# A change to a kernel

A Trainium2 kernel in raw Bass. Each change is traced through the code before it is run; then its result is given, and at the end why.

## The inputs

From the reference program:

~~~python
D_MODEL = 1024
BATCH = 1
SEQ = 256
DEPTH = 2
N_EVEN = (DEPTH + 1) // 2
N_ODD = DEPTH // 2
RMS_EPS = 1e-6
GDN_HEADS = 4
GDN_DK = 128
GDN_DV = 128
GDN_CONV = 4
GDN_CHUNK = 64
GDN_QK = GDN_HEADS * GDN_DK
GDN_VD = GDN_HEADS * GDN_DV
GDN_SPLITS = (GDN_QK, GDN_QK, GDN_VD, GDN_VD, GDN_HEADS, GDN_HEADS)
GDN_COLS = sum(GDN_SPLITS)
RWKV_HEADS = 8
RWKV_HEAD = 64
RWKV_DIM = RWKV_HEADS * RWKV_HEAD
DECAY_LORA = 32
AAA_LORA = 32
MV_LORA = 32
GATE_LORA = 96
RWKV_LN_EPS = 64e-5
RWKV_SPLITS = (RWKV_DIM, RWKV_DIM, RWKV_DIM, DECAY_LORA, AAA_LORA, GATE_LORA)
RWKV_COLS = sum(RWKV_SPLITS)
EV_COLS = GDN_COLS + RWKV_COLS
MIX_WIDTH_EVEN = GDN_VD + RWKV_DIM
DIL_PATTERNS = ((128, 1), (512, 4), (2048, 16))
N_DIL_GROUPS = len(DIL_PATTERNS)
DIL_HEADS = 8
DIL_HEAD_DIM = 64
DIL_WIDTH = DIL_HEADS * DIL_HEAD_DIM
DIL_QKV = N_DIL_GROUPS * DIL_WIDTH
OD_COLS = 3 * DIL_QKV
ATT_BLOCK = 128
ROPE_THETA = 10000.0
N_GROUPS = 4
EXPERTS_PER_GROUP = 4
EXPERT_FF = 256
~~~

The reference program's inputs, by name, type and shape:

~~~text
x: float32 [1, 256, 1024]
positions: int32 [1, 256]
ev_norm: float32 [1, 1024]
ev_w_in: float32 [1, 1024, 3752]
rwkv_vres_down: float32 [0, 1024, 32]
ev_w_out: float32 [1, 1024, 1024]
gdn_conv_w: float32 [1, 4, 1536]
gdn_A_log: float32 [1, 4]
gdn_dt_bias: float32 [1, 4]
gdn_norm: float32 [1, 128]
rwkv_mu: float32 [1, 1696]
rwkv_w0: float32 [1, 512]
rwkv_w2: float32 [1, 32, 512]
rwkv_a0: float32 [1, 512]
rwkv_a2: float32 [1, 32, 512]
rwkv_g2: float32 [1, 96, 512]
rwkv_k_k: float32 [1, 512]
rwkv_k_a: float32 [1, 512]
rwkv_r_k: float32 [1, 8, 64]
rwkv_ln_w: float32 [1, 512]
rwkv_ln_b: float32 [1, 512]
rwkv_vres_mu: float32 [0, 32]
rwkv_v0: float32 [0, 512]
rwkv_v2: float32 [0, 32, 512]
od_norm: float32 [1, 1024]
od_w_in: float32 [1, 1024, 4608]
od_w_out: float32 [1, 512, 1024]
ffn_norm: float32 [2, 1024]
moe_w_group: float32 [2, 1024, 4]
moe_w_expert: float32 [2, 4, 1024, 4]
moe_w1: float32 [2, 16, 1024, 256]
moe_w3: float32 [2, 16, 1024, 256]
moe_w2: float32 [2, 16, 256, 1024]
final_norm: float32 [1024]
~~~

## The kernel

This version passes the check below. Parts that the changes do not touch are left out, as marked.

~~~python
from contextlib import ExitStack
import numpy as np
import concourse.bass as bass
from concourse import mybir
P = 128
F32 = mybir.dt.float32
F32R = mybir.dt.float32r
I32 = mybir.dt.int32
U32 = mybir.dt.uint32
ALU = mybir.AluOpType
ACT = mybir.ActivationFunctionType
AX = mybir.AxisListType
ADD, SUB, MUL, MAX, EQ = ALU.add, ALU.subtract, ALU.mult, ALU.max, ALU.is_equal
# ... lines 14 to 16 left out
NT = S // P
KC = D // P
RMS_EPS = 1e-6
GH, GD = 4, 128
CONV = 4
RH, RD = 8, 64
RT = RH * RD // P
LORA_W, LORA_A, LORA_G = 32, 32, 96
LN_EPS = 64e-5
# ... lines 26 to 31 left out
AB = 3
# ... lines 33 to 68 left out
class PsumPlan:
# ... lines 70 to 80 left out
    def add(self, name, reader):
        assert name not in self.index, name
        self.index[name] = len(self.jobs)
        self.jobs.append((name, reader, self.first, self.first_bank, self.norm))
# ... lines 85 to 87 left out
    def made(self, name):
        return self.index[name] + 1
    def emptied(self, name):
        n = self.index[name]
        reader = self.jobs[n][1]
        return self.sems[reader], sum(1 for job in self.jobs[:n + 1] if job[1] == reader)
# ... lines 94 to 100 left out
class Stream:
    SLOTS = 3
    def __init__(self, plan):
        self.plan = plan
# ... lines 105 to 107 left out
    def add(self, loads, release, low_by):
        self.units.append((loads, release))
        self.low_by.append(low_by)
# ... lines 111 to 123 left out
        return self.sems["made"], self.plan.made(release)
def trunk(nc, x, positions, ev_norm, ev_w_in, ev_w_out, gdn_conv_w, gdn_A_log, gdn_dt_bias, gdn_norm, rwkv_mu,
# ... lines 126 to 132 left out
    def sem(name):
        return ctx.enter_context(nc.semaphore(name))
    consts = sb("consts", [P, const_mats.shape[1]])
    def const(name):
        a, w = CP[name]
        return consts[:, a:a + w]
# ... lines 139 to 176 left out
    KQ = w_(18432, 2048).rearrange("p (h c s n) -> p h c s n", h=GH, c=2, s=2)
    GM = w_(20480, 2048).rearrange("p (q s n) -> p q s n", s=2, n=P)
    zr = w_(22528, 1024).rearrange("p (t n) -> p t n", t=NT)
    UG = w_(23552, 1024).rearrange("p (q n) -> p q n", n=P)
    kbT = w_(24576, 1024).rearrange("p (s n) -> p s n", s=2)
# ... lines 182 to 184 left out
    gvrow = hn[:, 1, :].rearrange("p (t n) -> p t n", t=NT)
# ... lines 186 to 189 left out
    convv = w_(6706, 1024).rearrange("p (t n) -> p t n", t=4)
# ... lines 191 to 193 left out
    conv_out = [KQ[:, :, :, 0, :], KQ[:, :, :, 1, :], convv.rearrange("p h (c n) -> p h c n", c=2)]
# ... lines 195 to 198 left out
    vnew = w_(17920, 512)
    r1 = w_(26112, 512)
    state_g = w_(26624, 512).rearrange("p (h n) -> p h n", h=GH)
    tmpd = w_(27136, 512)
    ycat = w_(8192, 2048).rearrange("p (t n) -> p t n", t=NT)
# ... lines 204 to 217 left out
    sm = {}
    at = GC0 = 0
    for name, n in (("ssq", 2), ("rstd", 2), ("ab", 16), ("beta", 8), ("gx", 8), ("ga", 8), ("gg", 8), ("gc", 8),
                    ("glast", 8), ("egc", 8), ("kd", 8), ("fs", 4), ("bonus", 16), ("stat", 8), ("var", 24),
# ... lines 222 to 224 left out
        sm[name] = small[:, at:at + n]
# ... lines 226 to 231 left out
    made, act_read, dve_read = sem("made"), sem("act_read"), sem("dve_read")
    s_act, s_dve, s_pool = sem("act_steps"), sem("dve_steps"), sem("pool_steps")
    d_const, d_x, d_par, d_small, d_mask = sem("d_const"), sem("d_x"), sem("d_par"), sem("d_small"), sem("d_mask")
    d_gains = sem("d_gains")
    d_fin, d_out = sem("d_fin"), sem("d_out")
    landed = [sem(f"landed{b}") for b in range(Stream.SLOTS)]
    high, low_pool, low_dve, used = sem("high"), sem("low_pool"), sem("low_dve"), sem("used")
    first_sums = sem("first_sums")
    d_late, half_done = sem("d_late"), sem("half_done")
    ones_set, pads_set, m4_zero = sem("ones_set"), sem("pads_set"), sem("m4_zero")
    router_split_h, router_split = sem("router_split_h"), sem("router_split")
    rms_ready, hn_ready = sem("rms_ready"), sem("hn_ready")
    mixl_ready, lorain_ready, sgate_ready = sem("mixl_ready"), sem("lorain_ready"), sem("sgate_ready")
    kksq_ready, rkr_ready, cols_ready, decay_in, decay_out = (sem("kksq_ready"), sem("rkr_ready"), sem("cols_ready"),
                                                               sem("decay_in"), sem("decay_out"))
    fv_ready, convv_ready, conv_done, silu_in, silu_exp = (sem("fv_ready"), sem("convv_ready"), sem("conv_done"),
                                                           sem("silu_in"), sem("silu_exp"))
    conv_silu, rden_ready, beta_done = sem("conv_silu"), sem("rden_ready"), sem("beta_done")
    gsq_ready, kq_ready = sem("gsq_ready"), sem("kq_ready")
    gate_in, gate_exp, g_ready, ug_ready, dt_in, dt_exp, gc_exp = (sem("gate_in"), sem("gate_exp"), sem("g_ready"),
                                                                   sem("ug_ready"), sem("dt_in"), sem("dt_exp"),
                                                                   sem("gc_exp"))
    one_head, terms_ready = sem("one_head"), sem("terms_ready")
    var_ready, deviation_ready = sem("var_ready"), sem("deviation_ready")
    r1_ready, z_exp, ycat_ready = sem("r1_ready"), sem("z_exp"), sem("ycat_ready")
    x_ready = sem("x_ready")
    route_in, route_exp, gates_ready = sem("route_in"), sem("route_exp"), sem("gates_ready")
    kknorm_done, kqnorm_done, gT_high, gT_low = sem("kknorm_done"), sem("kqnorm_done"), sem("gT_high"), sem("gT_low")
    columns_low = sem("columns_low")
    h_made, silu_done, g_made, gT_made, gT_copied, y_made = (sem("h_made"), sem("silu_done"), sem("g_made"),
                                                             sem("gT_made"), sem("gT_copied"), sem("y_made"))
    q_zeros = sem("q_zeros")
    trig_in, trig_done, rope_ready, roped = sem("trig_in"), sem("trig_done"), sem("rope_ready"), sem("roped")
    scores_ready, probs_ready, out_ready = sem("scores_ready"), sem("probs_ready"), sem("out_ready")
    plan = PsumPlan({"act": act_read, "dve": dve_read})
    def plan_norm(tag):
        for n in range(4):
            plan.add(f"{tag}nt{n}", "dve")
    def plan_router(tag):
        plan.segment(6, norm=4)
        plan.add(f"{tag}rt", "dve")
        plan.add(f"{tag}rl", "dve")
# ... lines 274 to 276 left out
        FORM += [("m", q) for q in (2 * k, 2 * k + 1) if k < 8]
        FORM += [("i0", k - 1)] if k else []
    INV0 = [(l, g) for l in range(1, LEVELS) for g in range(6)]
    plan.add("params", "dve")
    plan_norm("a")
    for n, e in (("loraA", "act"), ("loraB", "act"), ("ab", "act"), ("k0", "act"), ("k1", "act"),
                 ("wz0", "act"), ("wz1", "act"), ("az0", "act"), ("az1", "act"),
                 ("r0", "act"), ("r1", "act"), ("ss0", "act"), ("ss1", "act"), ("v0", "act"), ("v1", "act"),
# ... lines 285 to 294 stand in the diff
        if n == 0:
            plan.add(f"i1_{l}_{g}", "dve")
        if n + 1 < len(INV0):
            l1, g1 = INV0[n + 1]
            plan.add(f"i1_{l1}_{g1}", "dve")
        plan.add(f"i2_{l}_{g}", "dve")
        plan.add(f"i3_{l}_{g}", "dve")
    for n, e in (("w0", "act"), ("gz0", "dve"), ("u0", "act"), ("gs1", "act"), ("st", "dve"), ("y0", "act"),
                 ("gp1", "dve"), ("go0", "act"), ("w1", "act"), ("gz1", "dve"), ("u1", "act"), ("go1", "act"),
                 ("gos", "dve"), ("y1", "act"), ("lg0", "dve"), ("lg1", "dve")):
        plan.add(n, e)
    for n in range(4):
        plan.add(f"yt{n}", "dve")
    for t in range(NT):
        for half in range(2):
            plan.add(f"op{t}{half}", "dve")
# ... lines 311 to 313 left out
    for s in range(9):
        for t in range(NT):
            plan.add(f"s{s}{t}", "dve" if s < 6 else "act")
        if 1 <= s <= 6:
            for t in range(NT):
                plan.add(f"qt{s - 1}{t}", "act")
    HT_ = [(h, t) for h in range(AH) for t in range(NT)]
    def plan_scores(h, t):
        plan.add(f"sc{h}{t}a", "dve")
        if t:
            plan.add(f"sc{h}{t}b", "dve")
    for n in range(-AB, len(HT_)):
        if n + AB < len(HT_):
            plan_scores(*HT_[n + AB])
        if 0 <= n + 1 < len(HT_):
            h, t = HT_[n + 1]
            plan.add(f"pt{h}{t}a", "act")
            if t:
                plan.add(f"pt{h}{t}b", "act")
        if n >= 0:
            plan.add("pv%d%d" % HT_[n], "act")
    for n in range(2):
        plan.add(f"at{n}", "dve")
    for t in range(NT):
        for half in range(2):
            plan.add(f"ao{t}{half}", "dve")
# ... lines 340 to 348 left out
    def unit_cols(loads, release, low_by):
        stream.add([(("cols", a, n), src) for a, n, src in loads], release, low_by)
# ... lines 351 to 353 left out
    def add_strip(src, c0, last, low_by, pool_first=0):
        for j in range(4):
            stream.add([(("chunks", 0, 512), src[:, 2 * j:2 * j + 2, c0:c0 + 512])], last if j == 3 else "used",
                       "pool" if j < pool_first else low_by)
    def add_rows(src, n, last, low_by):
        for c in range(n):
            stream.add([(("row", 0, D), src[:, c, :])], last if c == n - 1 else "used", low_by)
    def hidden_loads(layer, e, u):
        return [(("chunks", FF * k, FF), expert(w, layer, e).rearrange("(p c) f -> p c f", c=KC)[:, 2 * u:2 * u + 2, :])
                for k, w in enumerate((moe_w1, moe_w3))]
# ... lines 364 to 367 left out
    def add_moe(layer):
        first = len(stream.units)
        for e in range(NE + 1):
            if e < NE:
                for u in range(4):
                    stream.add(hidden_loads(layer, e, u), "h_made" if u == 3 else "used",
                               "pool" if e == 0 and u < Stream.SLOTS else "dve")
            if e:
                for k in range(2):
                    stream.add(down_load(layer, e - 1, k), "y_made" if k else "used", "dve")
# ... lines 378 to 407 left out
    def _(sp):
# ... lines 409 to 411 left out
        for n, src in enumerate((ev_norm[0], ffn_norm[0], od_norm[0], ffn_norm[1])):
            sp.dma_start(gains[:, n, :], src.rearrange("(p c) -> p c", c=KC)).then_inc(d_gains, 16)
# ... lines 414 to 422 left out
        for r, src, n in rows:
            sp.dma_start(prow[r:r + n, :], src).then_inc(d_par, 16)
        sp.dma_start(prow[P_MUL:P_MUL + 1, 0:64], rwkv_mu[:, 1536:1600]).then_inc(d_par, 16)
        sp.dma_start(prow[P_MUL + 1:P_MUL + 2, 0:96], rwkv_mu[:, 1600:1696]).then_inc(d_par, 16)
        def load(g, loads=None, i=None, per_round=None):
# ... lines 428 to 431 left out
            for (kind, a, n), src in loads:
                dst = view(raw, g, kind)
                dst = dst[:, a:a + n] if kind == "row" else dst[:, :, a:a + n]
                sp.dma_start(dst, src).then_inc(landed[stream.slot(g)], 16)
# ... lines 436 to 448 left out
        for dst, src in small_dmas:
            sp.dma_start(dst, src, allow_slow_non_contiguous=True).then_inc(d_small, 16)
# ... lines 451 to 453 left out
        for dst, src in ((lnw, rwkv_ln_w[0].partition_broadcast(P).rearrange("p (h n) -> p h n", h=4)),
                         (lnb, rwkv_ln_b[0].partition_broadcast(P).rearrange("p (h n) -> p h n", h=4)),
                         (g2sb, rwkv_g2[0].rearrange("p (h n) -> p h n", h=4))):
            sp.dma_start(dst, src).then_inc(d_late, 16)
# ... lines 458 to 480 left out
    def _(pool):
# ... lines 482 to 501 left out
        pool.wait_ge(made, plan.made("gvt1"))
        nc.gpsimd.memset(w_(6656, 1536), 0.0).then_inc(m4_zero, 1)
        steps = [0]
        def step(ins):
            steps[0] += 1
            ins.then_inc(s_pool, 1)
            pool.wait_ge(s_pool, steps[0])
        pool.wait_ge(*plan.emptied("z1"))
        pool.wait_ge(d_small, 16 * SMALL_DMAS)
        pool.wait_ge(*plan.emptied("bon"))
        pool.wait_ge(*plan.emptied("vt1"))
        pool.wait_ge(made, plan.made("m15"))
        pool.wait_ge(d_late, 48)
        for t in range(NT):
            zh = zr[:, t, :].rearrange("p (h n) -> p h n", h=GH)
            step(nc.gpsimd.tensor_tensor(zh, zh, gnw[:, :].unsqueeze(1).broadcast_to([P, GH, GD]), MUL))
            step(nc.gpsimd.tensor_tensor(vb[:, t, :].rearrange("p (h n) -> p h n", h=RH),
                                         vrow[:, t, :].rearrange("p (h n) -> p h n", h=RH),
                                         sm["bonus"][:, 8 * t:8 * t + 8].unsqueeze(2).broadcast_to([P, RH, RD]), MUL))
            vh = vb[:, t, :].rearrange("p (h n) -> p h n", h=4)
            nc.gpsimd.tensor_tensor(vh, vh, lnb, ADD).then_inc(terms_ready, 1)
        for g in range(U_EVO + Stream.SLOTS, MOE[0] + Stream.SLOTS):
            low_part(g)
        for g in range(U_OD, U_OD + Stream.SLOTS):
            low_part(g)
        pool.wait_ge(made, plan.made("cnt3"))
        nc.gpsimd.memset(qkT[:, 0:12, :], 0.0).then_inc(q_zeros, 1)
        nc.gpsimd.memset(w_(26496, 4 * S), 0.0).then_inc(q_zeros, 1)
        nc.gpsimd.memset(hn[:, :, :], 0.0).then_inc(q_zeros, 1)
        for s in range(6):
            for t in range(NT):
                n = NT * s + t
                pool.wait_ge(rope_ready, n + 1)
                nc.gpsimd.tensor_tensor(qkv[:, t, 512 * s:512 * s + 512], rtmp[:, n % 2, 0, 0:512],
                                        rtmp[:, n % 2, 1, 0:512], ADD).then_inc(roped, 1)
# ... lines 537 to 539 left out
    def _(act):
        steps = [0]
        def step(ins):
            steps[0] += 1
            ins.then_inc(s_act, 1)
            act.wait_ge(s_act, steps[0])
        def take(name):
            act.wait_ge(made, plan.made(name))
            return psum[:, plan.bank(name), :]
        def load_sqrt():
            step(nc.scalar.activation(sm["unused"], eps6[:, 0:1], ACT.Sqrt))
        def norm_squares(k):
            load_sqrt()
            for t in range(NT):
                act.wait_ge(*((d_x, 16 * NT) if k == 0 else (x_ready, NT * (k - 1) + t + 1)))
                ssq, rstd = sm["ssq"][:, t:t + 1], sm["rstd"][:, t:t + 1]
                step(nc.scalar.activation(hn[:, t, :], X[:, t, :], ACT.Square, accum_out=ssq))
                nc.scalar.activation(rstd, ssq, ACT.Sqrt, scale=1.0 / D, bias=eps6[:, 0:1]).then_inc(rms_ready, 1)
# ... lines 558 to 562 left out
        def high_part(g, i=None, rounds=(6, 6)):
# ... lines 564 to 568 left out
            nc.scalar.copy(wh[:, stream.slot(g), :], raw[:, stream.slot(g), :]).then_inc(high, 1)
        def columns_high(tag, k):
            if k == 0:
                act.wait_ge(d_gains, 16 * 4)
            for n in range(4):
                b_ = take(f"{tag}nt{n}")
                for j in range(2):
                    c = 2 * n + j
                    ins = nc.scalar.activation(hTh[:, c, :], b_[:, 256 * j:256 * j + 256], ACT.Copy,
                                               scale=gains[:, k, c:c + 1])
# ... lines 579 to 585 left out
        nc.scalar.copy(routerh[:, :], router_flat[:, :]).then_inc(router_split_h, 1)
        b = take("loraA")
        nc.scalar.copy(rawL[0:72, 0, 1:257], b[0:72, 0:256]).then_inc(act_read, 1)
        highs(4)
        b = take("loraB")
        nc.scalar.copy(rawL[0:96, 1, 1:257], b[0:96, 0:256]).then_inc(act_read, 1)
        highs(5)
        b = take("ab")
        nc.scalar.copy(sm["ab"], b[:, 0:16]).then_inc(act_read, 1)
        def raw_tiles(buf, pad, tile, name, last):
            highs(last + 1 + Stream.SLOTS)
            b_ = take(name)
            nc.scalar.copy(buf[:, tile:tile + 2, pad:pad + 256], b_.rearrange("p (t n) -> p t n", t=2)
                           ).then_inc(act_read, 1)
# ... lines 600 to 604 left out
        for k, (name, dst) in enumerate((("wz0", fsg), ("wz1", fsg), ("az0", fal), ("az1", fal))):
            b = take(name)
            for j in range(2):
                t = 2 * (k % 2) + j
                ins = nc.scalar.activation(dst[:, t, :], b[:, 256 * j:256 * j + 256], ACT.Sigmoid,
                                           bias=par[:, P_W0 + 4 * (k // 2) + t:P_W0 + 4 * (k // 2) + t + 1])
            ins.then_inc(act_read, 1)
        act.wait_ge(*plan.emptied("ab"))
        abv = sm["ab"].rearrange("p (c s h) -> p c s h", c=2, s=2)
        nc.scalar.activation(sm["beta"].rearrange("p (c h) -> p c h", c=2), abv[:, :, 1, :],
# ... lines 615 to 618 left out
        for k in range(2):
            b = take(f"ss{k}")
            nc.scalar.activation(ft[:, 2 * k:2 * k + 2, :], b.rearrange("p (t n) -> p t n", t=2), ACT.Ln,
                                 bias=eps6[:, 0:1]).then_inc(act_read, 1)
        raw_tiles(rawB, 1, 8, "v0", U_K + 9)
        raw_tiles(rawB, 1, 10, "v1", U_K + 11)
        act.wait_ge(*plan.emptied("ss1"))
        nc.scalar.activation(ft, ft, ACT.Exp, scale=-0.5).then_inc(kknorm_done, 1)
        act.wait_ge(decay_in, 1)
        nc.scalar.activation(fe2, fd, ACT.Exp, scale=-DECAY).then_inc(decay_out, 1)
        act.wait_ge(decay_out, 1)
        nc.scalar.activation(fd, fd, ACT.Exp, scale=DECAY).then_inc(decay_out, 1)
        nc.scalar.activation(fdx, fdx, ACT.Exp, scale=-DECAY).then_inc(decay_out, 1)
        act.wait_ge(decay_in, 2)
        nc.scalar.activation(sm["fs"], sm["fs"], ACT.Exp, scale=-DECAY).then_inc(decay_out, 1)
# ... lines 634 to 638 left out
        for t in range(NT):
            b = take(f"vt{t}")
            nc.scalar.copy(vrow[:, t, :], b).then_inc(act_read, 1)
# ... lines 642 to 645 left out
        nc.scalar.activation(sm["ga"], sm["gg"], ACT.Exp, scale=-1.0).then_inc(gate_exp, 1)
        act.wait_ge(gate_exp, 2)
        nc.scalar.activation(sm["ga"], sm["ga"], ACT.Ln, bias=1.0).then_inc(gate_exp, 1)
        def silu_conv(n):
            act.wait_ge(silu_in, n + 1)
            nc.scalar.activation(conv_out[n], conv_out[n], ACT.Silu).then_inc(conv_silu, 1)
        silu_conv(0)
        silu_conv(1)
        highs(U_EVO + Stream.SLOTS)
# ... lines 655 to 666 stand in the diff
        act.wait_ge(*plan.emptied("gss3"))
        nc.scalar.activation(gtmp, gtmp, ACT.Exp, scale=-0.5).then_inc(kqnorm_done, 1)
        act.wait_ge(dt_in, 1)
# ... lines 670 to 678 stand in the diff
        one_head_of(Kt_odd, Kt, 1)
# ... lines 680 to 685 stand in the diff
        nc.scalar.mul(un, b, -1.0).then_inc(act_read, 1)
        b = take("gs1")
        nc.scalar.copy(state_g.rearrange("p h n -> p (h n)"), b).then_inc(act_read, 1)
        b = take("y0")
        nc.scalar.copy(ycat[:, 0, 512:1024], b).then_inc(act_read, 1)
        b = take("go0")
        nc.scalar.copy(ycat[:, 0, 0:512], b).then_inc(act_read, 1)
        b = take("w1")
        nc.scalar.copy(wsb, b).then_inc(act_read, 1)
        b = take("u1")
        nc.scalar.mul(un, b, -1.0).then_inc(act_read, 1)
        b = take("go1")
        nc.scalar.copy(ycat[:, 1, 0:512], b).then_inc(act_read, 1)
        b = take("y1")
        nc.scalar.copy(ycat[:, 1, 512:1024], b).then_inc(act_read, 1)
        load_sqrt()
        for t in range(NT):
            act.wait_ge(var_ready, t + 1)
            v = sm["var"][:, 12 * t:12 * t + 12]
            nc.scalar.activation(v, v, ACT.Sqrt).then_inc(deviation_ready, 1)
        for n in range(4):
            b = take(f"yt{n}")
            nc.scalar.copy(hTh[:, 2 * n:2 * n + 2, :], b.rearrange("p (c n) -> p c n", c=2)).then_inc(half_done, 1)
        highs(MOE[0])
        def moe(layer):
            act.wait_ge(route_in, 2 * layer + 1)
            nc.scalar.activation(sm["ge"], sm["ge"], ACT.Exp).then_inc(route_exp, 1)
            highs(MOE[layer] + 6)
            act.wait_ge(route_in, 2 * layer + 2)
            nc.scalar.activation(sm["dv"], sm["dv"], ACT.Exp).then_inc(route_exp, 1)
# ... lines 716 to 724 left out
            def transposed_high(e, i=None):
# ... lines 726 to 729 left out
                nc.scalar.copy(moegTh[:, :, :, :].rearrange("p t k n -> p t (k n)"),
# ... lines 731 to 754 left out
        def copy_qkT(s, t):
            b = take(f"qt{s}{t}").rearrange("p (j n) -> p j n", j=4)
            tokens = slice(P * t, P * t + P)
            if s >= AG:
                nc.scalar.copy(qkT[:, 4 * s:4 * s + 4, tokens], b).then_inc(act_read, 1)
            else:
                nc.scalar.copy(qkT[0:AD, 4 * s:4 * s + 4, tokens], b[0:AD])
                o = hn[AD:P, s, :] if s < 2 else w_(26496, 4 * S)[AD:P]
                nc.scalar.copy(o.rearrange("p (j n) -> p j n", j=4)[:, :, tokens], b[AD:P]).then_inc(act_read, 1)
        for s in range(9):
            for t in range(NT):
                if t == 0:
                    highs(min(U_OD + 4 * s + 4 + Stream.SLOTS, MOE[1]))
                if s >= 6:
                    b = take(f"s{s}{t}")
                    nc.scalar.copy(qkv[:, t, 512 * s:512 * s + 512], b).then_inc(act_read, 1)
# ... lines 771 to 783 left out
        def transposed_probs(n):
# ... lines 785 to 789 left out
            nc.scalar.copy(pT[:, n % 2, 0:w], b_[:, 0:w]).then_inc(act_read, 1)
            if t:
                b_ = take(f"pt{h}{t}b")
                nc.scalar.copy(pT[:, n % 2, 512:768], b_[:, 0:256]).then_inc(act_read, 1)
        for n in range(-2, len(HT_)):
# ... lines 795 to 798 left out
            if n >= 0:
# ... lines 800 to 803 left out
                nc.scalar.activation(arow[:, t, AD * h:AD * h + AD], b[:, v], ACT.Copy,
                                     scale=sm["rden"][:, n % AB:n % AB + 1]).then_inc(act_read, 1)
        for n in range(2):
            b = take(f"at{n}")
            nc.scalar.copy(hTh[:, 2 * n:2 * n + 2, :], b.rearrange("p (c n) -> p c n", c=2)).then_inc(half_done, 1)
# ... lines 809 to 815 left out
    def _(pe):
# ... lines 817 to 841 left out
        def columns_there(tag, c):
            if tag and c % 2 == 0:
                pe.wait_ge(*plan.emptied(f"{tag}nt{c // 2}"))
# ... lines 845 to 895 left out
        pe.wait_ge(*plan.emptied("loraA"))
# ... lines 897 to 914 left out
        for k in range(2):
            b = fill(f"ss{k}")
            for j in range(2):
                ins = mm(b[:, 256 * j:256 * j + 256], const("heads64"), ft[:, 2 * k + j, :])
# ... lines 919 to 925 left out
        def four_transposes(name, of):
            b_ = fill(name)
            for j in range(4):
                ins_ = nc.tensor.transpose(b_[:, P * j:P * j + P], of(j), ident)
            ins_.then_inc(made, 1)
        pe.wait_ge(fv_ready, 1)
        for t in range(NT):
            four_transposes(f"vt{t}", lambda j: fv[:, j, P * t:P * t + P])
# ... lines 934 to 937 left out
        for t in range(NT):
            for j in range(RT):
                ins = mm(b[:, 8 * t + 2 * j:8 * t + 2 * j + 2], fr[:, j, P * t:P * t + P],
                         const("heads64")[:, 0:P:RD])
# ... lines 942 to 944 left out
        four_transposes("kt0", lambda j: Kt[:, j, 0:P])
        four_transposes("bt0", lambda j: Bt[:, j, 0:P])
        pe.wait_ge(ones_set, 1)
        pe.wait_ge(g_ready, 1)
        b = fill("gc")
        mm(b[:, 0:8], const("incl"), sm["gx"])
        mm(b[:, 8:16], ones[:, :], sm["gx"]).then_inc(made, 1)
        pe.wait_ge(ug_ready, 1)
        for m in range(2):
            b = fill(f"gb{m}")
            mm(b, ones[:, :], UG[:, 4 * m:4 * m + 4, :]).then_inc(made, 1)
        pe.wait_ge(gsq_ready, 1)
# ... lines 957 to 965 stand in the diff
            b = fill(f"ga{n}")
            for j in range(2):
                q = 2 * n + j
# ... lines 969 to 974 stand in the diff
            c, h = q // RH, q % RH
            j, v_ = h // 2, slice(P * c, P * c + P)
            b_ = fill(f"m{q}")
            mm(b_[:, 0:256], (Bt, Bt_odd)[h % 2][:, j, v_], AR[:, j, c, :, :])
            mm(b_[:, 256:512], (Kt, Kt_odd)[h % 2][:, j, v_], AR[:, j, c, :, :]).then_inc(made, 1)
        def first_level(k):
            pe.wait_ge(*plan.emptied(f"m{2 * k + 1}" if k < 8 else "ga3"))
            b_ = fill(f"i0_{k}")
            for j in range(2):
                q = 2 * k + j
                mm(b_[:, 256 * j:256 * j + P], lt(q), const("neg"))
                ins_ = mm(b_[:, 256 * j + P:256 * j + 256], const("neg"), lt(q))
            ins_.then_inc(made, 1)
        for kind, q in FORM:
            if kind == "m":
                if q == 0:
                    pe.wait_ge(one_head, 4)
# ... lines 992 to 994 left out
        def inv1(n):
            l, g = INV0[n]
            pe.wait_ge(*plan.emptied(f"i3_{l - 1}_{g}" if l > 1 else f"i0_{2 * g + 1}"))
# ... lines 998 to 1003 left out
        for n, (l, g) in enumerate(INV0):
            if n + 1 < len(INV0):
                inv1(n + 1)
            pe.wait_ge(*plan.emptied(f"i1_{l}_{g}"))
            for k, name in enumerate(("i2", "i3")):
# ... lines 1009 to 1016 left out
        pe.wait_ge(*plan.emptied(f"i3_{LEVELS - 1}_5"))
        def hcol(h):
            return slice(RD * h, RD * h + RD)
        def rw_w(c):
            b_ = fill(f"w{c}")
            if c:
                pe.wait_ge(*plan.emptied("st"))
# ... lines 1024 to 1029 left out
        def rw_u(c):
            pe.wait_ge(*plan.emptied(f"w{c}"))
# ... lines 1032 to 1035 left out
        def rw_y(c):
            b_ = fill(f"y{c}")
            pe.wait_ge(*plan.emptied(f"u{c}"))
# ... lines 1039 to 1045 left out
        def gcol(h):
            return slice(GD * h, GD * h + GD)
        def gd(name, lhs, rhs):
            b_ = fill(name)
            for h in range(GH):
# ... lines 1051 to 1053 left out
        gd("gz0", lambda h: tinv[:, 16 + h, 1, :], lambda h: gvrow[:, 0, gcol(h)])
        rw_u(0)
        pe.wait_ge(*plan.emptied("gz0"))
        gd("gs1", lambda h: kdec[:, gcol(h)], lambda h: vnew[:, gcol(h)])
        b = fill("st")
        pe.wait_ge(*plan.emptied("u0"))
        for j in range(RT):
            mm(b[:, P * j:P * j + P], kbT[:, 0, P * j:P * j + P], vrow[:, 0, P * j:P * j + P], True, False)
            ins = mm(b[:, P * j:P * j + P], kbT[:, 1, P * j:P * j + P], un[:, P * j:P * j + P], False, True)
        ins.then_inc(made, 1)
        rw_y(0)
        pe.wait_ge(*plan.emptied("gs1"))
        gd("gp1", lambda h: KQ[:, h, 1, 0, :], lambda h: state_g[:, h, :])
        gd("go0", lambda h: GM[:, h, 1, :], lambda h: vnew[:, gcol(h)])
        rw_w(1)
        pe.wait_ge(r1_ready, 1)
        gd("gz1", lambda h: tinv[:, 20 + h, 1, :], lambda h: r1[:, gcol(h)])
        rw_u(1)
        pe.wait_ge(*plan.emptied("gz1"))
        gd("go1", lambda h: GM[:, 4 + h, 1, :], lambda h: vnew[:, gcol(h)])
        gd("gos", lambda h: KQ[:, h, 1, 1, :], lambda h: state_g[:, h, :])
        rw_y(1)
        pe.wait_ge(sgate_ready, 1)
        pe.wait_ge(d_late, 48)
        for t in range(NT):
            b = fill(f"lg{t}")
            mm(b, sgate[:, P * t:P * t + P], g2sb).then_inc(made, 1)
        banks = [fill(f"yt{n}") for n in range(4)]
        for t in range(NT):
            pe.wait_ge(ycat_ready, t + 1)
            for c in range(KC):
                at_ = 256 * (c % 2) + P * t
                ins = nc.tensor.transpose(banks[c // 2][:, at_:at_ + P], ycat[:, t, P * c:P * c + P], ident)
                if t == NT - 1 and c % 2:
                    ins.then_inc(made, 1)
        pe.wait_ge(*plan.emptied("yt3"))
        row_block([f"op{t}{half}" for t in range(NT) for half in range(2)], U_EVO, KC)
        def router_logits(tag, layer):
            pe.wait_ge(router_split, 1)
            b_ = fill(f"{tag}rt")[:, 0:S]
            for c in range(KC):
# ... lines 1095 to 1098 left out
        def router_rows(tag):
            pe.wait_ge(*plan.emptied(f"{tag}rt"))
# ... lines 1101 to 1105 left out
        def moe(tag, layer):
# ... lines 1107 to 1166 left out
            pe.wait_ge(*plan.emptied(f"{tag}rl"))
# ... lines 1168 to 1196 left out
        pe.wait_ge(*plan.emptied("qt51"))
        pe.wait_ge(*plan.emptied("s81"))
# ... lines 1199 to 1208 left out
        for n in range(-AB, len(HT_)):
# ... lines 1210 to 1213 left out
            if n >= 0:
                h, t = HT_[n]
                pe.wait_ge(*plan.emptied(f"pt{h}{t}{'b' if t else 'a'}"))
# ... lines 1217 to 1223 left out
        pe.wait_ge(*plan.emptied("pv71"))
# ... lines 1225 to 1232 left out
        pe.wait_ge(*plan.emptied("at1"))
# ... lines 1234 to 1237 left out
    def _(dve):
        counts = {}
        def then(ins, s_=None):
            s_ = s_ or s_dve
            counts[id(s_)] = counts.get(id(s_), 0) + 1
            ins.then_inc(s_, 1)
            dve.wait_ge(s_, counts[id(s_)])
        V = nc.vector
        def take(name):
            dve.wait_ge(made, plan.made(name))
            return psum[:, plan.bank(name), :]
        def tt(o, a, b_, op, s_=None):
            then(V.tensor_tensor(o, a, b_, op), s_)
        def ts(o, a, s1, s2, op0, op1=None, s_=None):
            if op1 is None:
                then(V.tensor_scalar(o, a, s1, None, op0), s_)
            else:
                then(V.tensor_scalar(o, a, s1, s2, op0, op1), s_)
        def stt(o, a, s1, b_, op0, op1, s_=None):
            then(V.scalar_tensor_tensor(out=o, in0=a, scalar=s1, in1=b_, op0=op0, op1=op1), s_)
        def reduce(o, a, op, s_=None):
            then(V.tensor_reduce(o, a, AX.X, op), s_)
        halves = [0]
        def rms_rows(tag, k):
# ... lines 1262 to 1266 left out
            for n in range(4):
# ... lines 1268 to 1270 left out
                for j in range(2):
                    c = 2 * n + j
                    ins = V.scalar_tensor_tensor(out=hTl[:, c, :], in0=b_[:, 256 * j:256 * j + 256],
# ... lines 1274 to 1299 left out
        dve.wait_ge(*plan.emptied("loraB"))
# ... lines 1301 to 1304 left out
        def shift(n, name, dst, mu):
            dve.wait_ge(*plan.emptied(name))
# ... lines 1307 to 1314 left out
        tt(ft, fkk, fkk, MUL, s_=kksq_ready)
        dve.wait_ge(*plan.emptied("az1"))
# ... lines 1317 to 1326 left out
        tt(fdx, fd, fsg, SUB, s_=decay_in)
# ... lines 1328 to 1347 left out
        def convolve(n, name, tile0):
            dve.wait_ge(*plan.emptied(name))
            for j in range(4):
                o = conv_out[n][:, j]
                for i in range(CONV):
                    tap = rawA[:, 4 * n + j, i:i + 256].rearrange("p (c n) -> p c n", c=2)
                    wt = par[:, P_CONV + 12 * i + tile0 + j:P_CONV + 12 * i + tile0 + j + 1]
                    last = i == CONV - 1 and j == 3
                    if i == 0:
                        ts(o, tap, wt, None, MUL)
                    else:
                        stt(o, tap, wt, o, MUL, ADD, s_=silu_in if last else None)
# ... lines 1360 to 1362 left out
        tt(ch(sm["gx"]), abv[:, :, 0, :], gab[:, 1, :].unsqueeze(1).broadcast_to([P, 2, GH]), ADD)
        stt(sm["gg"], sm["gx"], -1.0, sm["gx"], MUL, MAX, s_=gate_in)
        ts(sm["gx"], sm["gx"], 0.0, None, MAX)
        then(V.tensor_copy(tinv4[:, 16:48], ident.unsqueeze(1).broadcast_to([P, 32, P])))
# ... lines 1367 to 1369 left out
        tt(sm["gx"], sm["gx"], sm["ga"], ADD)
        stt(ch(sm["gx"]), ch(sm["gx"]), -1.0, sm["eal"].unsqueeze(1).broadcast_to([P, 2, GH]), MUL, MUL, s_=g_ready)
        dve.wait_ge(made, plan.made("vt1"))
        tt(UG, const("incl").unsqueeze(1).broadcast_to([P, 8, P]), sm["gx"].unsqueeze(2).broadcast_to([P, 8, P]), MUL,
           s_=ug_ready)
        kqf = w_(18432, 2048)
        dve.wait_ge(conv_silu, 2)
        tt(gtmp, kqf, kqf, MUL, s_=gsq_ready)
        b = take("bon")
        then(V.tensor_copy(sm["bonus"], b[:, 0:16]), dve_read)
        then(V.tensor_copy(tinv4[:, 0:16], ident.unsqueeze(1).broadcast_to([P, 16, P])))
        convolve(2, "gv1", 8)
        b = take("gc")
        then(V.tensor_copy(sm["gc2"], b[:, 0:16]), dve_read)
        tt(sm["kd"], sm["glast"], sm["gc"], SUB)
        for m in range(2):
            b = take(f"gb{m}").rearrange("p (q n) -> p q n", q=4)
            o = GM[:, 4 * m:4 * m + 4, 1, :]
            tt(o, b, sm["gc"][:, 4 * m:4 * m + 4].unsqueeze(2).broadcast_to([P, 4, P]), SUB, s_=dve_read)
            tt(o, o, const("far").unsqueeze(1).broadcast_to([P, 4, P]), ADD, s_=dt_in if m else None)
        dve.wait_ge(kqnorm_done, 1)
        inv = gtmp.rearrange("p (h c s n) -> p h c s n", h=GH, c=2, s=2)
        tt(KQ[:, :, :, 0, :], KQ[:, :, :, 0, :], inv[:, :, :, 0, :], MUL)
        stt(KQ[:, :, :, 1, :], KQ[:, :, :, 1, :], float(GD) ** -0.5, inv[:, :, :, 1, :], MUL, MUL, s_=kq_ready)
        dve.wait_ge(dt_exp, 1)
        for q in range(8):
            stt(GM[:, q, 0, :], GM[:, q, 1, :], sm["beta"][:, q:q + 1], const("strict"), MUL, MUL)
        dve.wait_ge(gc_exp, 2)
        b = take("gkt")
        tt(kdec.rearrange("p (h n) -> p h n", h=GH), b.rearrange("p (h n) -> p h n", h=GH),
           sm["kd"][:, 0:4].unsqueeze(2).broadcast_to([P, GH, GD]), MUL, s_=dve_read)
        for n in range(4):
            b = take(f"ga{n}")
            gmv = GM[:, 2 * n:2 * n + 2, :, :].rearrange("p q s n -> p (q s n)")
            tt(gmv, gmv, b, MUL, s_=dve_read)
# ... lines 1405 to 1407 left out
        causal2 = consts[:, a0:a0 + 2 * P].bitcast(U32).unsqueeze(1).broadcast_to([P, 2, 2 * P])
        a0 = CP["level0"][0]
        assert CP["level0t"][0] == a0 + P
        pairs2 = consts[:, a0:a0 + 2 * P].bitcast(U32).unsqueeze(1).broadcast_to([P, 2, 2 * P])
        for kind, q in FORM:
# ... lines 1413 to 1418 left out
            then(V.copy_predicated(o, mask_, b.rearrange("p (s n) -> p s n", s=2)), dve_read)
        def masked_product(n):
            l, g = INV0[n]
            b_ = take(f"i1_{l}_{g}").rearrange("p (q n) -> p q n", q=4)
            tt(Gb[:, n % 3, :].rearrange("p (q n) -> p q n", q=4), b_,
               const(f"level{l}").unsqueeze(1).broadcast_to([P, 4, P]), MUL, s_=dve_read)
        masked_product(0)
        for n, (l, g) in enumerate(INV0):
            if n + 1 < len(INV0):
                masked_product(n + 1)
            for k, name in enumerate(("i2", "i3")):
                b = take(f"{name}_{l}_{g}")
                q = 4 * g + 2 * k
                if l < LEVELS - 1:
                    o = tinv[:, q:q + 2, :, :].rearrange("p q s n -> p (q s n)")
                    tt(o, o, b, SUB, s_=dve_read)
                else:
                    tt(tinv[:, q:q + 2, 1, :], tinv[:, q:q + 2, 1, :],
                       b.rearrange("p (q s n) -> p q s n", q=2, s=2)[:, :, 1, :], SUB, s_=dve_read)
        def h4(m):
            return m.rearrange("p (h n) -> p h n", h=GH)
        def per_head(m, c):
            return m[:, 4 * c:4 * c + 4].unsqueeze(2).broadcast_to([P, GH, GD])
        b = take("gz0")
        tt(h4(vnew), h4(b), per_head(sm["beta"], 0), MUL, s_=dve_read)
        b = take("st")
        dve.wait_ge(decay_out, 4)
        for j in range(RT):
            stt(state_r[:, j, :], b[:, P * j:P * j + P], sm["fs"][:, j:j + 1], const("heads64"), MUL, MUL,
                s_=dve_read if j == RT - 1 else None)
        b = take("gp1")
        tt(h4(tmpd), h4(b), per_head(sm["egc"], 1), MUL, s_=dve_read)
        tt(r1, gvrow[:, 1, :], tmpd, SUB, s_=r1_ready)
        b = take("gz1")
        dve.wait_ge(made, plan.made("go0"))
        tt(h4(vnew), h4(b), per_head(sm["beta"], 1), MUL, s_=dve_read)
        def h8(m):
            return m.rearrange("p (h n) -> p h n", h=RH)
        def b8(m):
            return m.unsqueeze(2).broadcast_to([P, RH, RD])
        def variances(t):
            var = sm["var"][:, 12 * t:12 * t + 12]
            if t == 0:
                dve.wait_ge(*plan.emptied("go0"))
            o = ycat[:, t, 0:512]
            tt(tmpd, o, o, MUL)
            reduce(var[:, 0:GH], h4(tmpd), ADD)
            ts(var[:, 0:GH], var[:, 0:GH], 1.0 / GD, RMS_EPS, MUL, ADD)
            if t:
                dve.wait_ge(*plan.emptied("y1"))
            o = ycat[:, t, 512:1024]
            reduce(sm["stat"], h8(o), ADD)
            ts(sm["stat"], sm["stat"], 1.0 / RD, None, MUL)
            tt(h8(o), h8(o), b8(sm["stat"]), SUB)
            tt(tmpd, o, o, MUL)
            reduce(var[:, GH:12], h8(tmpd), ADD)
            ts(var[:, GH:12], var[:, GH:12], 1.0 / RD, LN_EPS, MUL, ADD, s_=var_ready)
        def outputs(t):
            var = sm["var"][:, 12 * t:12 * t + 12]
            dve.wait_ge(deviation_ready, t + 1)
            dve.wait_ge(terms_ready, t + 1)
            then(V.reciprocal(var, var))
            o = ycat[:, t, 0:512]
            tt(h4(o), h4(o), var[:, 0:GH].unsqueeze(2).broadcast_to([P, GH, GD]), MUL)
            tt(o, o, zr[:, t, :], MUL)
            o = ycat[:, t, 512:1024]
            tt(h8(o), h8(o), b8(var[:, GH:12]), MUL)
            tt(h4(o), h4(o), lnw, MUL)
            tt(o, o, vb[:, t, :], ADD)
            b_ = take(f"lg{t}")
            tt(o, o, b_, MUL, s_=dve_read)
            then(V.memset(sm["mark"], 0.0), ycat_ready)
        variances(0)
        b = take("gos")
        tt(h4(tmpd), h4(b), per_head(sm["egc"], 1), MUL, s_=dve_read)
        dve.wait_ge(*plan.emptied("go1"))
        tt(ycat[:, 1, 0:512], ycat[:, 1, 0:512], tmpd, ADD)
        variances(1)
        outputs(0)
        outputs(1)
        def add_residual(prefix):
            for t in range(NT):
                for half in range(2):
                    b_ = take(f"{prefix}{t}{half}")
                    o = X[:, t, 512 * half:512 * half + 512]
                    tt(o, o, b_, ADD, s_=dve_read)
                then(V.memset(sm["mark"], 0.0), x_ready)
        columns_low_of([f"yt{n}" for n in range(4)])
        add_residual("op")
        def pairs(m, n=4):
            return m.rearrange("p (t n) -> p t n", t=NT)
        def top(dst, src, best):
            tt(pairs(dst), pairs(src), best.unsqueeze(2).broadcast_to([P, NT, 4]), EQ)
            tt(pairs(dst), pairs(dst), const("rank4").unsqueeze(1).broadcast_to([P, NT, 4]), MUL)
            reduce(sm["gt2"], pairs(dst), MAX)
            tt(pairs(dst), pairs(dst), sm["gt2"].unsqueeze(2).broadcast_to([P, NT, 4]), EQ)
        def route(tag, layer):
            b_ = take(f"{tag}rt")
            then(V.tensor_copy(logitsT[:, :], b_[0:NG + NE, 0:S]), dve_read)
            b_ = take(f"{tag}rl")
            then(V.tensor_copy(sm["logits"], b_[:, 0:40]), dve_read)
            lg = sm["logits"].rearrange("p (t n) -> p t n", t=NT)
            reduce(sm["gm"], lg[:, :, 0:NG], MAX)
            tt(pairs(sm["ge"]), lg[:, :, 0:NG], sm["gm"].unsqueeze(2).broadcast_to([P, NT, NG]), SUB, s_=route_in)
            then(V.tensor_copy(pairs(sm["gt"]), lg[:, :, 0:NG]))
# ... lines 1524 to 1527 left out
            tt(prod, el, pairs(sm["goh"]).unsqueeze(2).broadcast_to([P, NT, 4, NG]), MUL)
            reduce(pairs(sm["sel"]), prod, ADD)
            reduce(sm["v1"], pairs(sm["sel"]), MAX)
            top(sm["oh1"], sm["sel"], sm["v1"])
            stt(sm["s2"], sm["oh1"], -3.0e38, sm["sel"], MUL, ADD)
            reduce(sm["v2"], pairs(sm["s2"]), MAX)
# ... lines 1534 to 1537 left out
            reduce(sm["pg"], pairs(sm["ge"]), ADD)
            then(V.reciprocal(sm["pg"], sm["pg"]))
            ts(sm["i1"], sm["dv"], 1.0, None, ADD)
            then(V.reciprocal(sm["i1"], sm["i1"]))
            tt(sm["i1"], sm["i1"], sm["pg"], MUL)
            tt(sm["i2"], sm["i1"], sm["dv"], MUL)
            tt(pairs(sm["oh1"]), pairs(sm["oh1"]), sm["i1"].unsqueeze(2).broadcast_to([P, NT, 4]), MUL)
            tt(pairs(sm["oh2"]), pairs(sm["oh2"]), sm["i2"].unsqueeze(2).broadcast_to([P, NT, 4]), MUL)
            tt(sm["inn"], sm["oh1"], sm["oh2"], ADD)
            for t in range(NT):
                ins = V.tensor_tensor(gates[:, t, :].rearrange("p (g e) -> p g e", g=NG),
                                      pairs(sm["goh"])[:, t, :].unsqueeze(2).broadcast_to([P, NG, 4]),
                                      pairs(sm["inn"])[:, t, :].unsqueeze(1).broadcast_to([P, NG, 4]), MUL)
                then(ins)
        def moe(tag, layer):
            route(tag, layer)
            def gate(e, i=None):
                v = NE * layer + e + 1
                dve.wait_ge(silu_done, v if i is None else i * 2 + v)
                for t in range(NT):
                    ge = gates[:, t, e:e + 1] if i is None else gates[:, t, bass.ds(i * 2 + e, 1)]
                    ins_ = V.scalar_tensor_tensor(out=moeg[:, t, :], in0=moes[:, t, :], scalar=ge,
                                                  in1=psum[:, 4 + 2 * (e % 2) + t, FF:2 * FF], op0=MUL, op1=MUL)
                ins_.then_inc(g_made, 1)
            def transposed_low(e, i=None):
                v = NE * layer + e + 1
                dve.wait_ge(gT_high, v if i is None else i * 2 + v)
                V.tensor_tensor(moegTl[:, :, :, :].rearrange("p t k n -> p t (k n)"),
# ... lines 1566 to 1583 left out
            for t in range(NT):
                dve.wait_ge(*((y_made, NE * (layer + 1)) if t else (first_sums, layer + 1)))
                for half in range(2):
                    o = X[:, t, 512 * half:512 * half + 512]
                    tt(o, o, psum[:, 2 * t + half, :], ADD, s_=x_ready if half else None)
# ... lines 1589 to 1616 left out
        for s in range(6):
            for t in range(NT):
# ... lines 1619 to 1624 left out
                for a in range(2):
# ... lines 1626 to 1628 left out
                    ins = V.tensor_tensor(o[:, 1, :, a, :], b[:, :, 1 - a, :], sb_, MUL)
# ... lines 1630 to 1651 left out
        for n in range(-AB, len(HT_)):
            if n >= 0:
                dve.wait_ge(probs_ready, n + 1)
                if n >= AB:
                    dve.wait_ge(*plan.emptied("pv%d%d" % HT_[n - AB]))
# ... lines 1657 to 1690 left out
~~~

## The check

Each version is built for the chip and then run in the instruction-level simulator with its race detector on. The run must end, and the outputs must be finite and agree with the reference within bounds. A version can fail by a data race, a semaphore race, a deadlock, NaN or inf, wrong values, a read of memory that it has not written, or a refusal by the build. The simulator fills memory that was never written with NaN and refuses most reads of bytes that still belong to an earlier tile.

## Change 1, to the kernel above

~~~diff
--- before.py
+++ after.py
@@ -285,10 +285,9 @@
                  ("gk0", "act"), ("gk1", "act"), ("gq0", "act"), ("gq1", "act"), ("vt0", "act"), ("vt1", "act"),
                  ("gv0", "act"), ("gv1", "act"), ("bon", "dve"), ("z0", "act"), ("z1", "act"),
                  ("kt0", "act"), ("bt0", "act"), ("gc", "dve"), ("gb0", "dve"), ("gb1", "dve"),
-                 ("gss0", "act"), ("gss1", "act"), ("gss2", "act"), ("gss3", "act"), ("gvt0", "act"), ("gvt1", "act"), ("gkt", "dve")):
+                 ("gss0", "act"), ("gss1", "act"), ("gss2", "act"), ("gss3", "act"), ("gkt", "dve"), ("ga0", "dve"), ("ga1", "dve"), ("ga2", "dve"),
+                 ("ga3", "dve"), ("gvt0", "act"), ("gvt1", "act")):
         plan.add(n, e)
-    for n in range(4):
-        plan.add(f"ga{n}", "dve")
     for kind, q in FORM:
         plan.add(f"{kind}{q}" if kind == "m" else f"i0_{q}", "dve")
     for n, (l, g) in enumerate(INV0):
@@ -655,12 +654,6 @@
         for t in range(NT):
             b = take(f"z{t}")
             nc.scalar.activation(zr[:, t, :], b, ACT.Silu).then_inc(act_read, 1)
-        silu_conv(2)
-        for s, name in enumerate(("kt0", "bt0")):
-            b = take(name)
-            nc.scalar.copy(kbT[:, s, :], b).then_inc(act_read, 1)
-        def one_head_of(dst, src, h):
-            nc.scalar.activation(dst, src, ACT.Copy, scale=const("heads64")[:, RD * h:RD * h + 1]).then_inc(one_head, 1)
         for m in range(4):
             b = take(f"gss{m}")
             nc.scalar.activation(gtmp[:, 512 * m:512 * m + 512], b, ACT.Ln, bias=eps6[:, 0:1]).then_inc(act_read, 1)
@@ -670,9 +663,12 @@
         nc.scalar.activation(GM[:, :, 1, :], GM[:, :, 1, :], ACT.Exp).then_inc(dt_exp, 1)
         nc.scalar.activation(sm["egc"], sm["gc"], ACT.Exp).then_inc(gc_exp, 1)
         nc.scalar.activation(sm["kd"], sm["kd"], ACT.Exp).then_inc(gc_exp, 1)
-        for t in range(NT):
-            b = take(f"gvt{t}")
-            nc.scalar.copy(gvrow[:, t, :], b).then_inc(act_read, 1)
+        silu_conv(2)
+        for s, name in enumerate(("kt0", "bt0")):
+            b = take(name)
+            nc.scalar.copy(kbT[:, s, :], b).then_inc(act_read, 1)
+        def one_head_of(dst, src, h):
+            nc.scalar.activation(dst, src, ACT.Copy, scale=const("heads64")[:, RD * h:RD * h + 1]).then_inc(one_head, 1)
         act.wait_ge(made, plan.made("gb1"))
         one_head_of(Bt_odd, Bt, 1)
         act.wait_ge(kq_ready, 1)
@@ -680,6 +676,9 @@
         act.wait_ge(one_head, 2)
         one_head_of(Bt, Bt, 0)
         one_head_of(Kt, Kt, 0)
+        for t in range(NT):
+            b = take(f"gvt{t}")
+            nc.scalar.copy(gvrow[:, t, :], b).then_inc(act_read, 1)
         b = take("w0")
         nc.scalar.copy(wsb, b).then_inc(act_read, 1)
         b = take("u0")
@@ -957,9 +956,6 @@
         for m in range(4):
             b = fill(f"gss{m}")
             mm(b, ones[:, :], gtmp[:, 512 * m:512 * m + 512]).then_inc(made, 1)
-        pe.wait_ge(conv_silu, 3)
-        for t in range(NT):
-            four_transposes(f"gvt{t}", lambda j: convv[:, j, P * t:P * t + P])
         pe.wait_ge(kq_ready, 1)
         four_transposes("gkt", lambda j: KQ[:, j, 0, 0, :])
         for n in range(4):
@@ -969,6 +965,9 @@
                 c, h = q // GH, q % GH
                 ins = mm(b[:, 256 * j:256 * j + 256], KQ[:, h, c, 0, :], KQ[:, h, c, :, :])
             ins.then_inc(made, 1)
+        pe.wait_ge(conv_silu, 3)
+        for t in range(NT):
+            four_transposes(f"gvt{t}", lambda j: convv[:, j, P * t:P * t + P])
         def lt(q):
             return m4[:, q, 0:P] if q < 16 else GM[:, q - 16, 0, :]
         def rwkv_products(q):
~~~

### Trace

1. The diff, hunk by hunk:
   - Plan list: after `gss3` the order becomes `gkt, ga0..ga3, gvt0, gvt1`. It was `gvt0, gvt1, gkt, ga0..ga3`. `kt0` and `bt0` stay before `gc`. Banks and counts of `made`, `act_read` and `dve_read` follow.
   - ACT, after `z0`/`z1`: `silu_conv(2)`, the `kt0`/`bt0` copies into `kbT` and the helper `one_head_of` are taken out.
   - ACT, after the `sm["kd"]` Exp: those three are put in, and the `gvt` copies leave.
   - ACT, after `one_head_of(Kt, Kt, 0)`: the `gvt` copies into `gvrow` arrive.
   - PE: the wait `conv_silu, 3` and the `gvt` transposes leave the place before `kq_ready`.
   - PE: they reappear after the `ga` products.

2. PE order against plan order. PE now fills `kt0, bt0, gc, gb0, gb1, gss0..3, gkt, ga0..3, gvt0, gvt1`, then the `m`/`i0` jobs. The plan lists the same sequence, so `made(name) = index + 1` still matches PE's increments here.

3. DVE order against plan order. DVE empties `bon, gc, gb0, gb1, gkt, ga0..ga3`, then the FORM jobs. Both `gvt` jobs have reader `act`, so moving them past `ga3` changes no DVE count. That agrees.

4. ACT order against plan order. The act-read jobs in plan order here are `z0, z1, kt0, bt0, gss0, gss1, gss2, gss3, gvt0, gvt1`. The changed ACT code empties `z0, z1, gss0, gss1, gss2, gss3, kt0, bt0, gvt0, gvt1`. These differ. Does the difference matter? `emptied` returns `sum(1 for job in self.jobs[:n + 1] if job[1] == reader)`, which is purely a count along the plan.

5. Numbers. Let A be the `act_read` value after `z1`. Then `emptied("kt0")` is A+1, `emptied("bt0")` is A+2, `emptied("gss0")` is A+3 and `emptied("gss3")` is A+6. On ACT, the four Ln activations each carry `.then_inc(act_read, 1)`: A+1, A+2, A+3, A+4. The next line is `act.wait_ge(*plan.emptied("gss3"))`, which asks for A+6.

6. Can the missing two increments come from elsewhere? `act_read` counts jobs whose reader is `act`, and the printed increments are all on ACT. The two outstanding ones are in the loop `for s, name in enumerate(("kt0", "bt0"))`. It now stands after `act.wait_ge(dt_in, 1)`, the `GM` Exp and `silu_conv(2)`, all later in the same instruction stream. Before the change it stood ahead of the Ln loop, so A+6 was reached. A wait holds the stream of its own engine, and each engine has its own program counter (the Trainium skill, "Trainium Architecture"). ACT therefore never reaches these copies.

7. Could A already be higher than planned? The earlier printed reads take the plan's order one for one, and `take("z0")`, `take("z1")` are unchanged. The hunk's context shows no further `act_read` increment between `z1` and the wait. The previous code met this same wait with A+6 exactly, so a surplus would have to come from a changed line, and none adds one.

8. What the other engines do meanwhile. Does PE stop before `gss3`, or do the false counts cause a race first? If banks rotate over eight, which the left-out plan lines decide, `gss3` would reuse `kt0`'s bank, guarded by A+1. `gss0`'s Ln meets that count although `kt0` is still unread. PE would then overwrite the transpose. The conflicting ACT read of `kt0` lies behind the blocked wait and never issues, so the overwrite that executes is PE after PE on that bank. This would be a lost operand, but not the first symptom.

9. Spread of the stall. `kqnorm_done` is incremented only by the Exp after the wait. DVE stops at `dve.wait_ge(kqnorm_done, 1)`, so `kq_ready` never comes. PE stops at `pe.wait_ge(kq_ready, 1)` before `gkt`. Pool stops at `made(gvt1)`. Nothing releases ACT.

10. Remaining moves. `silu_conv(2)` needs `silu_in` 3, from `convolve(2, ...)`, which precedes DVE's `gc` work. PE's `conv_silu` 3 does not depend on `gvt`. `one_head` 4 is reached before ACT takes `gvt0`, while PE needs it only at `m0`. These form no cycle of their own. `one_head_of` is still defined before its first use.

11. Weighing. The self-wait at A+4 against A+6 is met on every schedule and comes before the read of the endangered `kt0`. The forecast is a hang on ACT at `emptied("gss3")`, with DVE, PE and Pool stalled behind it.

Verdict before the run: it deadlocks (chance of passing: 2 in 100).

### Result

The version deadlocked.

~~~text
DeadlockException: Deadlock detected!
simulate(): machine quiescent with 20 timeline(s) still parked — deadlock:
  core 0 I-152: parked on SemWait { wait: SyncWait { sync_type: semaphore, id: 100, ant_name: Some("made"), wait_mode: sem_ge_imm, wait_value: Some(73), wait_reg: None }, receive_overhead_ns: 0 }
  core 0 I-2467: parked on SemWait { wait: SyncWait { sync_type: semaphore, id: 148, ant_name: Some("kq_ready"), wait_mode: sem_ge_imm, wait_value: Some(1), wait_reg: None }, receive_overhead_ns: 12 }
  core 0 I-5568: parked on SemWait { wait: SyncWait { sync_type: semaphore, id: 168, ant_name: Some("kqnorm_done"), wait_mode: sem_ge_imm, wait_value: Some(1), wait_reg: None }, receive_overhead_ns: 7 }
  core 0 I-560: parked on SemWait { wait: SyncWait { sync_type: semaphore, id: 100, ant_name: Some("made"), wait_mode: sem_ge_imm, wait_value: Some(47), wait_reg: None }, receive_overhead_ns: 35 }
  core 0 I-858: parked on SemWait { wait: SyncWait { sync_type: semaphore, id: 101, ant_name: Some("act_read"), wait_mode: sem_ge_imm, wait_value: Some(31), wait_reg: None }, receive_overhead_ns: 8 }
[cut]
~~~

## Trying a fix

Steps 4 to 6 hold the fault: `kqnorm_done` 1 and `kq_ready` 1 follow `act_read` parked at 31, `emptied("gss3")`. One order must rule plan, PE and ACT; moving `kt0`, `bt0` behind `gss3` in plan and PE keeps the copies after `silu_conv(2)`.

~~~diff
--- before.py
+++ after.py
@@ -285,6 +285,7 @@
                  ("gk0", "act"), ("gk1", "act"), ("gq0", "act"), ("gq1", "act"), ("vt0", "act"), ("vt1", "act"),
                  ("gv0", "act"), ("gv1", "act"), ("bon", "dve"), ("z0", "act"), ("z1", "act"),
-                 ("kt0", "act"), ("bt0", "act"), ("gc", "dve"), ("gb0", "dve"), ("gb1", "dve"),
-                 ("gss0", "act"), ("gss1", "act"), ("gss2", "act"), ("gss3", "act"), ("gkt", "dve"), ("ga0", "dve"), ("ga1", "dve"), ("ga2", "dve"),
+                 ("gc", "dve"), ("gb0", "dve"), ("gb1", "dve"),
+                 ("gss0", "act"), ("gss1", "act"), ("gss2", "act"), ("gss3", "act"), ("kt0", "act"), ("bt0", "act"),
+                 ("gkt", "dve"), ("ga0", "dve"), ("ga1", "dve"), ("ga2", "dve"),
                  ("ga3", "dve"), ("gvt0", "act"), ("gvt1", "act")):
         plan.add(n, e)
@@ -942,6 +943,4 @@
         row_strip(("z0", "z1"), U_Z)
         pe.wait_ge(cols_ready, 1)
-        four_transposes("kt0", lambda j: Kt[:, j, 0:P])
-        four_transposes("bt0", lambda j: Bt[:, j, 0:P])
         pe.wait_ge(ones_set, 1)
         pe.wait_ge(g_ready, 1)
@@ -957,4 +956,6 @@
             b = fill(f"gss{m}")
             mm(b, ones[:, :], gtmp[:, 512 * m:512 * m + 512]).then_inc(made, 1)
+        four_transposes("kt0", lambda j: Kt[:, j, 0:P])
+        four_transposes("bt0", lambda j: Bt[:, j, 0:P])
         pe.wait_ge(kq_ready, 1)
         four_transposes("gkt", lambda j: KQ[:, j, 0, 0, :])
~~~

ACT's reads `gss0..3, kt0, bt0, gvt0, gvt1` now match the plan, so the fourth Ln reaches `emptied("gss3")`. PE fills in the same order. ACT takes `bt0` before the in-place `one_head_of` writes, so the later transposes still read the unmasked `Kt` and `Bt`. The risk is a left-out guard that relied on the old order, or on `gvrow` being written before `one_head` 4; the bank waits likely cover that. Chance of passing: 82 in 100.

The patched version passed the check.

The pass confirms that plan, PE and ACT agree on the order of these jobs; the patched version was not run on a chip. The patch cures the fault: each count stands for the job it names. It gives up PE's early `kt0`/`bt0` transposes, which now follow `gss3`. By the code, ACT copies ahead of the `gss` reads would fit the failing version's plan as well. No left-out guard proved to need the old order.

## Why change 1 failed

`emptied` counts jobs along the plan, so a wait on it stands for the named job only where the reader has by then emptied just the jobs that the plan lists for it up to that one. Before the change ACT's copies into `kbT` stood ahead of the Ln loop, as the plan lists them. A chip would hang too: the wait is in the kernel, and the Trainium skill, "Trainium Architecture", gives each engine its own instruction stream.

The trace in hindsight. The forecast was right, by the right cause. Steps 4 to 6 decided it, and the stalls of step 9 all appear in the message. Step 7 rested partly on left-out ACT lines; the deadlock excludes a surplus of two. Step 8 rested on an assumed rotation over eight banks. Its early release of `kt0`'s bank was not run as a separate fault, and the patched version lacks it, since plan and ACT both place `kt0` and `bt0` after `gss3`.

To carry over. When reads of PSUM jobs move on one engine and waits are counts along a plan, list that reader's jobs in plan order beside its reads in code order, and at each wait on that count, on any engine, compare the count reached and the jobs behind it with the plan.
